# A change to a kernel

A Trainium2 kernel in Tile. Each change is traced through the code before it is run; then its result is given, and at the end why.

## The inputs

From the reference program:

~~~python
D_MODEL = 2048
BATCH = 1
SEQ = 256
DEPTH = 2
N_EVEN = (DEPTH + 1) // 2
N_ODD = DEPTH // 2
SSD_WIDTH = D_MODEL
SSD_HEAD_DIM = 64
SSD_HEADS = SSD_WIDTH // SSD_HEAD_DIM
SSD_GROUPS = 4
SSD_STATE = 128
SSD_CONV = 4
SSD_CHUNK = 256
SSD_CONV_DIM = SSD_WIDTH + 2 * SSD_GROUPS * SSD_STATE
ATT_HEADS = 16
ATT_HEAD_DIM = 128
ATT_WIDTH = ATT_HEADS * ATT_HEAD_DIM
MOBA_BLOCK = 256
MOBA_TOPK = 3
MOBA_Q_CHUNK = 64
ROPE_THETA = 500000.0
ROPE_DIM = ATT_HEAD_DIM // 4
_Z_END = SSD_WIDTH
_XBC_END = _Z_END + SSD_CONV_DIM
_DT_END = _XBC_END + SSD_HEADS
_Q_END = _DT_END + ATT_WIDTH
_K_END = _Q_END + ATT_WIDTH
_V_END = _K_END + ATT_WIDTH
IN0_WIDTH = _V_END + ATT_WIDTH
SPLITS0 = (_Z_END, _XBC_END, _DT_END, _Q_END, _K_END, _V_END)
MIX0_WIDTH = SSD_WIDTH + ATT_WIDTH
S5_WIDTH = D_MODEL
S5_GROUP = 16
S5_GROUPS = S5_WIDTH // S5_GROUP
S5_STATE = 64
S5_SCAN_CHUNK = 128
S5_C_STD = 0.5
DEEPNORM_ALPHA = (2 * DEPTH) ** 0.25
DEEPNORM_BETA = (8 * DEPTH) ** -0.25
~~~

The reference program's inputs, by name, type and shape:

~~~text
x: float32 [1, 256, 2048]
in0_w: float32 [1, 2048, 13344]
conv_w: float32 [1, 4, 3072]
conv_b: float32 [1, 3072]
dt_bias: float32 [1, 32]
a_log: float32 [1, 32]
ssd_d: float32 [1, 32]
ssd_norm_g: float32 [1, 2048]
out0_w: float32 [1, 4096, 2048]
in1_w: float32 [1, 2048, 4096]
s5_lam_re: float32 [1, 128, 64]
s5_lam_im: float32 [1, 128, 64]
s5_log_dt: float32 [1, 128]
s5_b_re: float32 [1, 128, 64, 16]
s5_b_im: float32 [1, 128, 64, 16]
s5_c_re: float32 [1, 128, 16, 64]
s5_c_im: float32 [1, 128, 16, 64]
s5_d: float32 [1, 2048]
glu_w: float32 [1, 2048, 4096]
out1_w: float32 [1, 2048, 2048]
ln_g: float32 [2, 2048]
ln_b: float32 [2, 2048]
~~~

## The kernel

This version passes the check below. Parts that the changes do not touch are left out, as marked.

~~~python
import math
from collections import deque
from contextlib import ExitStack
import numpy as np
import concourse.bass as bass
from concourse import mybir
F32 = mybir.dt.float32
F32R = mybir.dt.float32r
AF = mybir.ActivationFunctionType
OP = mybir.AluOpType
PSUM = bass.MemoryType.PSUM
DRAM = bass.MemoryType.DRAM
P = 128
S = 256
D = 2048
KT = D // P
UK = 2
CU = KT // UK
# ... lines 19 to 25 stand in the diff
NEG = -1e30
SCALE = 128.0 ** -0.5
MAGIC = 12582912.0
PI_C1 = 6.28125
PI_C2 = float(np.float16(2 * math.pi - PI_C1))
PI_C3 = 2 * math.pi - PI_C1 - PI_C2
PI_LIM = 3.1415925
# ... lines 33 to 35 left out
CONST = {}
PARAM = {}
def _fields(table, spec):
    at = 0
# ... lines 40 to 43 left out
NCONST = _fields(CONST, [("ident", 128), ("causal", 256), ("tril", 128), ("smask", 4),
# ... lines 45 to 47 left out
def _constants():
    c = np.zeros((P, NCONST), np.float32)
    def put(name, a):
        lo, hi = CONST[name]
        c[: a.shape[0], lo:hi] = a.reshape(a.shape[0], -1)
    i = np.arange(P)
    put("ident", np.eye(P, dtype=np.float32))
# ... lines 55 to 74 left out
def _blocks(w0, w1, order):
    w0, w1 = (w.reshape(KT // 2, 2, P, 512)[order] for w in (w0, w1))
    pairs = [[w0[:, 0], w1[:, 1]], [w0[:, 1], w1[:, 0]]]
    return np.stack([np.concatenate(p, 2) for p in pairs], 1).reshape(-1, P, UK * 512)
def _layout(inp):
# ... lines 80 to 96 left out
    order = list(range(16, 28)) + list(range(16)) + list(range(28, 32))
    tail = list(range(16, 32)) + list(range(16))
    a["wo0"] = np.concatenate([_chunk(w[tail if c == 3 else order, :, 512 * c : 512 * c + 512].reshape(4096, 512)) for c in range(4)], 0)
# ... lines 100 to 105 left out
    blocks = [_blocks(gw[:, 512 * g : 512 * g + 512], gw[:, 2048 + 512 * g : 2560 + 512 * g], [abs(k) for k in STEPS[g]]) for g in (1, 2, 3)]
# ... lines 107 to 110 left out
    def put(name, m):
        lo, hi = PARAM[name]
        pr[: m.shape[0], lo:hi] = m.reshape(m.shape[0], -1)
# ... lines 114 to 122 left out
    def two(m):
# ... lines 124 to 141 left out
def trunk(tc, io, out):
    nc = tc.nc
    V, A, G, T = nc.vector, nc.scalar, nc.gpsimd, nc.tensor
    count = [0]
    def nm(s):
        count[0] += 1
        return f"{s}_{count[0]}"
    with ExitStack() as top:
        enter = top.enter_context
        cst = enter(tc.tile_pool(name="cst", bufs=1))
        slot = enter(tc.tile_pool(name="slot", bufs=1))
        st = enter(tc.tile_pool(name="st", bufs=4))
        main = enter(tc.tile_pool(name="main", bufs=1, space=PSUM))
# ... lines 155 to 157 left out
        def C(name):
            lo, hi = CONST[name]
            return ct[:, lo:hi]
        def PR(name):
            lo, hi = PARAM[name]
            return pt[:, lo:hi]
        ident = C("ident")
# ... lines 165 to 180 left out
        line = {}
# ... lines 182 to 197 left out
        def split(n, raw, wh, wl, high=None):
# ... lines 199 to 206 left out
        def split_to(i):
            while nsplit[0] <= min(i, len(units) - 1):
# ... lines 209 to 214 left out
                raw = st.tile([P, UK, 512], F32, tag="raw", name=nm("raw"))
                if n == 0:
                    wh = st.tile([P, UK, 512], F32R, tag="wh", name=nm("wh"))
                    wl = st.tile([P, UK, 512], F32R, tag="wl", name=nm("wl"))
# ... lines 219 to 234 left out
                wh = pool.tile([P, UK, 512], F32R, tag=th, name=nm("wh"))
                wl = pool.tile([P, UK, 512], F32R, tag=tl, name=nm("wl"))
                split(n, raw, wh, wl)
        jobs = deque()
# ... lines 239 to 263 left out
        def banks():
            turnno[0] += 1
            return [main.tile([P, 512], F32, tag=f"m{turnno[0] % 2}{o}", name=nm("main")) for o in range(2)]
        def xmm(ps, o, wpair, j, hk, start, stop, cs=slice(0, 2 * S), acc=None):
            (xh, xl), k = hk
            wh, wl = wpair
            sl = slice(o * P, o * P + P)
            for i, (l, r) in enumerate(((xh, wh), (xh, wl), (xl, wh))):
                end = T.matmul((ps[o] if acc is None else acc)[:, cs], l[:, k, sl], r[:, j, cs], start=start and i == 0, stop=stop and i == 2,
                         skip_group_check=True)
            lastmm[0] = end
        def pairmm(ps, wpair, j, o, hk, start, stop, terms=(0, 1)):
# ... lines 276 to 284 left out
        def product_pairs(hl, wide=None):
            ps = wide or banks()
            nu = CU if wide else CU // 2
            for u in range(nu):
# ... lines 289 to 296 left out
                with inline(T):
                    for part in ([steps[:nj], steps[nj:]] if last else [steps]):
                        for terms, (j, o) in [(t, s) for t in ((0,), (1,)) for s in part]:
                            pairmm(ps, wpair, j, o, hl(u * nj + j), u == 0 and j == 0, last and j == nj - 1, terms)
# ... lines 301 to 303 left out
        def joined(dst, p):
            A.activation(dst, p[:, S : 2 * S], AF.Copy)
            V.tensor_tensor(dst, p[:, 0:S], dst, op=OP.add)
        def wmm(ps, u, nu, hl, wpair, late=None):
            pv = [p.rearrange("p (f n) -> p f n", n=S) for p in ps]
            wh, wl = wpair
# ... lines 310 to 312 left out
            for terms in ((0, 2), (1,)) if late else ((0, 1, 2),):
                if late and terms == (1,):
                    late()
                for j, o in steps:
                    first, end = u == 0 and j == 0, u == nu - 1 and j == UK - 1
                    (xh, xl), k = hl(u * UK + j)
                    sl = slice(o * P, o * P + P)
                    for i in terms:
                        l, r = ((wh, xh), (wh, xl), (wl, xh))[i]
                        T.matmul(pv[o // 2][:, o % 2, :], l[:, j, sl], r[:, k, :],
                                 start=first and i == 0 and o % 2 == 0, stop=end and i == 2 and o % 2 == 1,
                                 skip_group_check=True)
        def product(kind, hl, nu=CU, prelude=None, late=None):
            ps = banks()
            for u in range(nu):
# ... lines 328 to 331 left out
                if kind == "w":
                    wmm(ps, u, nu, hl, wpair, late if u == 0 else None)
                else:
                    last = u == nu - 1
                    steps = [(j, o) for o in range(2) for j in range(UK)] if last else [(j, o) for j in range(UK) for o in range(2)]
                    for j, o in steps:
                        xmm(ps, o, wpair, j, hl(u * UK + j), u == 0 and j == 0, last and j == UK - 1)
# ... lines 339 to 341 left out
        def product_pair(hl, between, after):
            pss = [banks(), banks()]
            for lo, hi in ((0, CU - 2), (CU - 2, CU)):
                for n, ps in enumerate(pss):
                    for u in range(lo, hi):
                        split_to(unit[0] + 3)
                        wpair = ready.pop(unit[0])
                        for j in range(UK):
                            for o in range(2):
                                xmm(ps, o, wpair, j, hl(u * UK + j), u == 0 and j == 0, u == CU - 1 and j == UK - 1)
# ... lines 352 to 355 left out
                if lo == 0:
                    between()
        def product_apart(hl, nu, nk, after, mid=None, spare=None):
            ps = banks()
            for u in range(nu - nk):
                split_to(min(unit[0] + 3 + u, unit[0] + nu - u + 3))
                wpair = ready.pop(unit[0])
                for j in range(UK):
                    for o in range(2):
                        xmm(ps, o, wpair, j, hl(u * UK + j), u == 0 and j == 0, False)
# ... lines 366 to 369 left out
            for o in range(2):
                parted = 2 if spare and o == 1 else 0
                for i in range(nk - parted):
                    split_to(min(base + i + 3, base + nk + 3))
                    u = nu - nk + i
                    with ExitStack() as pin:
                        if mid and o == 1 and i == nk - 2:
                            pin.enter_context(tc.issue_after(mid().ins))
                        for j in range(UK):
                            xmm(ps, o, ready[base + i], j, hl(u * UK + j), u == 0 and j == 0, u == nu - 1 and j == UK - 1)
                    pump(nk - 1 - i)
                if parted:
# ... lines 382 to 384 left out
                    for cs, acc in ((slice(0, S), None), (slice(S, 2 * S), part)):
                        for u, j in steps:
                            xmm(ps, o, ready[base + u - nu + nk], j, hl(u * UK + j), acc is not None and (u, j) == steps[0],
                                (u, j) == steps[-1], cs, acc)
                    ps = ps + [part]
                after(ps, o)
                if o == 0:
                    drain()
# ... lines 393 to 401 stand in the diff
        G.memset(wide.bitcast(F32), 0.0)
        G.memset(idle.bitcast(F32), 0.0)
        def warm(n, z=idle):
            px, m = aux(), min(z.shape[1], P)
            for i in range(n):
                T.matmul(px[:m, 0 : z.shape[1]], z[:, 0:m], z, start=i == 0, stop=i == n - 1)
        xx = big("AB", [P, 2, KT, S], F32R)
# ... lines 409 to 417 left out
        auxp = ax.enter_context(tc.tile_pool(name="auxp", bufs=4, space=PSUM))
        with ExitStack() as l0:
            wk = l0.enter_context(tc.tile_pool(name="wk", bufs=1))
            pp = l0.enter_context(tc.tile_pool(name="pp", bufs=1))
            def a4(shape, dt=F32):
                return wk.tile(shape, dt, tag="a4", bufs=6, name=nm("a4"))
            def b3(shape):
                return wk.tile(shape, F32, tag="b3", bufs=4, name=nm("b3"))
            def c2(shape):
                return wk.tile(shape, F32, tag="c2", bufs=3, name=nm("c2"))
            def xpiece(i):
                def go():
                    f = chained if i <= FIRST else lambda e, f, *a, **kw: f(*a, **kw)
                    xr = a4([P, UK, S])
                    f(nc.sync, nc.sync.dma_start, xr, io["xt"][:, UK * i : UK * i + UK, :])
                    ks = slice(UK * i, UK * i + UK)
                    f(A, A.activation, xh[:, ks, :], xr, AF.Copy)
                    f(V, V.tensor_tensor, xl[:, ks, :], xr, xh[:, ks, :].bitcast(F32), op=OP.subtract)
                    if i == 5:
                        nc.sync.dma_start(pt, io["params"])
                return go
# ... lines 439 to 443 left out
            def xpart(k):
                xr = xr0[k]
                chained(A, A.activation, xh[:, k, :], xr, AF.Copy)
                chained(V, V.tensor_tensor, xl[:, k, :], xr, xh[:, k, :].bitcast(F32), op=OP.subtract)
# ... lines 448 to 453 left out
            def dt_mm():
                wdt = a4([P, KT, 32])
                nc.sync.dma_start(wdt, io["wdt"])
                wdp = wk.tile([P, KT, 64], F32R, tag="a4", bufs=6, name="wdp")
                A.activation(wdp[:, :, 0:32], wdt, AF.Copy)
                V.tensor_tensor(wdp[:, :, 32:64], wdt, wdp[:, :, 0:32].bitcast(F32), op=OP.subtract)
# ... lines 460 to 467 left out
            def dt_jobs():
                h = {}
                def soft1():
                    h["d"], h["e"] = ([cf0[0:32, r, 3072 + S * i : 3072 + S * i + S] for i in range(4)] for r in range(2))
                    sx, na, e, r = h["d"]
                    A.activation(na, hdt["p"][32:64, :], AF.Copy)
# ... lines 474 to 484 left out
                def series(k0, k1):
                    def go():
                        u, w2, pl, dtv = h["e"]
                        for k in range(k0, k1, -1):
                            G.tensor_scalar(pl, pl, 1.0 / (2 * k + 1), None, op0=OP.add)
                            G.tensor_tensor(pl, pl, w2 if k else u, op=OP.mult)
                    return go
# ... lines 492 to 505 left out
                def turn():
                    sx, na, e, r = h["d"]
                    u, w2, pl, dtv = h["e"]
                    px = aux()
# ... lines 510 to 517 left out
            def conv_jobs(ps, ft, f0, acc):
                def tap(f, p):
                    def go():
                        src = c2([P, S])
                        joined(src, p)
                        A.activation(acc[:, f, :], src, AF.Identity, bias=cb[:, ft + f : ft + f + 1], scale=cw[:, ft + f, 3:4])
                        for k in (2, 1, 0):
                            sh = 3 - k
                            V.scalar_tensor_tensor(acc[:, f, sh:], src[:, : S - sh], cw[:, ft + f, k : k + 1], acc[:, f, sh:],
                                                   op0=OP.mult, op1=OP.add)
# ... lines 528 to 548 left out
            def cb_job(gs):
                def go():
                    pxs = [aux() for g in gs]
                    for px, g in zip(pxs, gs):
                        T.matmul(px[:, 0:256], bT[:, g, 0:P], cT[:, g, :], start=True, stop=True)
                        T.matmul(px[:, 256:384], bT[:, g, P:S], cT[:, g, P:S], start=True, stop=True)
                    for px, g in zip(pxs, gs):
                        V.tensor_tensor(cbm[:, g, 0:128], px[:, 0:128], C("tril"), op=OP.mult)
                        A.activation(cbm[:, g, 128:256], px[:, 128:256], AF.Copy)
                        V.tensor_tensor(cbm[:, g, 256:384], px[:, 256:384], C("tril"), op=OP.mult)
# ... lines 559 to 598 left out
            def table_jobs():
# ... lines 600 to 637 left out
                def power(k, a, b):
                    def go():
                        times(*([lam[:, i, :, n] for i in range(2)] for n in (k, a, b)), 128)
# ... lines 641 to 645 left out
                def qpower(i):
                    def go():
                        times(q(i), [m[:, 128:192] for m in (wr, wi)] if i == 3 else q(i + 1), [m[:, 128:192] for m in (lr, li)], 64)
                        if i % 2 == 0:
                            nc.gpsimd.dma_start(qd[i : i + 2].rearrange("s p x -> p s x"), tb[:, i, :].rearrange("p (s x) -> p s x", s=2))
# ... lines 651 to 653 left out
            def phasor_job(b):
                def go():
                    with tc.issue_after(turns[-1].ins):
                        phasors(b)
                return go
            def phasors(b):
                sl = slice(4 * b, 4 * b + 4)
                cs, p0, p1 = (c2([P, 2, 4, 64]) for _ in range(3))
# ... lines 662 to 676 left out
            def block_jobs(b):
# ... lines 678 to 712 left out
                def ets():
# ... lines 714 to 722 left out
                    for r in range(2):
                        dst = wb[b][:, 512 + 256 * r : 768 + 256 * r].rearrange("(h n) x -> n h x", h=2)
# ... lines 725 to 783 left out
            def head_jobs(k):
# ... lines 785 to 825 left out
                rest = lambda: None
# ... lines 827 to 835 left out
            def rms_job():
                px = aux()[:, 0:S]
# ... lines 838 to 841 left out
            def scale_job(f):
                def go():
                    for ft in (f, f + 1):
                        V.scalar_tensor_tensor(sz[:, ft, :], sz[:, ft, :], PR("normg")[:, ft : ft + 1], ssq, op0=OP.mult, op1=OP.mult)
                return go
            def sumsilu(ps, dst):
                def go():
                    for o in range(2):
                        joined(dst[:, o, :], ps[o])
                    A.activation(dst, dst, AF.Silu)
# ... lines 852 to 863 left out
            def rope_jobs(dst):
                def rot(i, ps):
                    def go():
                        q = dst[:, 2 * i : 2 * i + 2, :]
                        tm = b3([64, 2, S])
                        for o in range(2):
                            joined(q[:, o, :], ps[o])
                        V.tensor_tensor(tm[0:32], q[32:64], sinb[32:64], op=OP.mult)
                        V.tensor_tensor(tm[32:64], q[0:32], sinb[0:32], op=OP.mult)
                        V.tensor_tensor(q[0:64], q[0:64], cosb, op=OP.mult)
                        turns.append(G.tensor_tensor(q[0:64], q[0:64], tm, op=OP.add))
# ... lines 875 to 877 left out
            def attn_jobs(g, qT, kT, v, sg):
                for hp in range(2):
                    hold = {}
                    def score(i, hp=hp, hold=hold):
                        def go():
                            h = 2 * hp + i
                            if i == 0:
                                hold["sn"] = b3([P, 2, 384])
                                hold["mx"] = wk.tile([P, 4], F32, tag="mx", bufs=2, name=nm("mx"))
                                hold["sm"] = wk.tile([P, 4], F32, tag="sm", bufs=2, name=nm("sm"))
                            sn, mx, sm = hold["sn"], hold["mx"], hold["sm"]
                            px = aux()
                            T.matmul(px[:, 0:128], qT[:, h, 0:P], kT[:, h, 0:P], start=True, stop=True)
                            T.matmul(px[:, 128:384], qT[:, h, P:S], kT[:, h, :], start=True, stop=True)
                            m0, m1 = mx[:, 2 * i : 2 * i + 1], mx[:, 2 * i + 1 : 2 * i + 2]
                            V.tensor_tensor_reduce(out=sn[:, i, 0:128], in0=px[:, 0:128], in1=C("causal")[:, 128:256], scale=-SCALE,
                                                   scalar=-NEG, op0=OP.add, op1=OP.min, accum_out=m0)
                            V.tensor_tensor_reduce(out=sn[:, i, 128:384], in0=px[:, 128:384], in1=C("causal"), scale=-SCALE,
                                                   scalar=-NEG, op0=OP.add, op1=OP.min, accum_out=m1)
                            A.activation(sn[:, i, 0:128], sn[:, i, 0:128], AF.Exp, scale=-1.0, bias=m0, accum_out=sm[:, 2 * i : 2 * i + 1])
                            A.activation(sn[:, i, 128:384], sn[:, i, 128:384], AF.Exp, scale=-1.0, bias=m1,
                                         accum_out=sm[:, 2 * i + 1 : 2 * i + 2])
                        return go
                    def turn(hold=hold):
# ... lines 902 to 912 left out
                        for i in (1, 0):
                            A.activation(pT[:, i, :], pxs[i][:, 0:384], AF.Copy)
                    def pv(hp=hp, hold=hold):
                        pT = hold["pT"]
                        px = aux()
                        for i in range(2):
                            h = 2 * hp + i
                            hs = slice(h * P, h * P + P)
                            po = px[:, i * S : i * S + S]
# ... lines 922 to 929 left out
                        V.tensor_tensor(sv, px.rearrange("p (i n) -> p i n", i=2), sv, op=OP.mult)
                        A.activation(ybh[:, f : f + 2, :], sv, AF.Copy)
                        V.tensor_tensor(ybl[:, f : f + 2, :], sv, ybh[:, f : f + 2, :].bitcast(F32), op=OP.subtract)
                    jobs.extend([score(0), score(1), turn, pv])
            for g in range(4):
# ... lines 935 to 940 left out
                jobs.extend([lambda ps=ps, v=v, t=t: A.activation(v[:, t, :], ps[t], AF.Copy) for t in range(2)])
                if g == 0:
                    finish()
                    back.append(rms_job)
                    back.extend([scale_job(2 * f) for f in range(8)])
                    for b in range(16):
                        back.extend(block_jobs(b) + [phasor_job(b)])
                    goal[0] = unit[0] + 13 * CU + 6 * CU
                sg = a4([P, 4, S])
                for i in range(2):
                    ps = product_pairs(xpair)
                    jobs.append(sumsilu(ps, sg[:, 2 * i : 2 * i + 2, :]))
# ... lines 953 to 955 left out
            def ya_job(i):
                def go():
                    fs = slice(4 * i, 4 * i + 4)
                    A.activation(yah[:, fs, :], sz[:, fs, :], AF.Copy)
                    V.tensor_tensor(yal[:, fs, :], sz[:, fs, :], yah[:, fs, :].bitcast(F32), op=OP.subtract)
                return go
            for i in range(4):
                jobs.insert(3 * i, ya_job(i))
# ... lines 964 to 972 left out
            def res0(xr, ps, j, ts):
                t0, t1 = ts[0], ts[-1] + 1
                nc.sync.dma_start(xr[:, t0:t1, :], io["xn"][j][:, t0:t1, :])
                for t in ts:
                    dst = x1[0][:, t, 512 * j : 512 * j + 512]
                    V.scalar_tensor_tensor(dst, xr[:, t, :], ALPHA, ps[t], op0=OP.mult, op1=OP.add)
                    V.bn_stats(st0[:, t, j, :], dst)
            ps = product("x", mixhl, 2 * CU, prelude=lambda u: drain() if u == 4 else None)
            x1[0] = big("D", [P, 2, D])
            jobs.append(lambda ps=ps: res0(a4([P, 2, 512]), ps, 0, (0, 1)))
            for j in range(1, 3):
                ps = product("x", mixhl, 2 * CU)
                if j < 2:
                    jobs.append(lambda ps=ps, j=j: res0(a4([P, 2, 512]), ps, j, (0, 1)))
# ... lines 987 to 995 left out
        with ExitStack() as lt:
            tp = lt.enter_context(tc.tile_pool(name="tp", bufs=1))
            keep[0], keep[1] = tp, range(unit[0] + 2 * CU - NKEEP, unit[0] + 2 * CU)
            jobs.append(lambda ps=ps: res0(tp.tile([P, 2, 512], F32, tag="xr", name="xr2"), ps, 2, (0, 1)))
            x1n = x1[0]
            x1t = {}
            tail = {}
            base = keep[1][-1] + 1
            for i in range(4):
                room[base + 4 + i] = keep[1][i]
            def turn(t, f0):
                if not x1t:
                    x1t["p"] = big("CF", [P, 2, KT, S], F32R)
# ... lines 1009 to 1015 stand in the diff
                vt = tail[t, f0] = tp.tile([P, 4, P], F32, tag="vt", bufs=2, name=nm("vt"))
                for i in range(4):
                    f = f0 + i
                    g, b = PR("ln0g")[:, f : f + 1], PR("ln0b")[:, f : f + 1]
                    if engine is V:
                        chained(V, V.tensor_scalar, vt[:, i, :], px[:, i * P : i * P + P], g, b, op0=OP.mult, op1=OP.add)
# ... lines 1022 to 1029 stand in the diff
                xr = tp.tile([P, 2, 512], F32, tag="xr", name=nm("xr"))
                nc.sync.dma_start(xr[:, t : t + 1, :], io["xn"][3][:, t : t + 1, :])
                dst = x1n[:, t, 1536:]
                chained(V, V.scalar_tensor_tensor, dst, xr[:, t, :], ALPHA, ps[t], op0=OP.mult, op1=OP.add)
                chained(V, V.bn_stats, st0[:, t, 3, :], dst)
                chained(V, V.bn_aggr, mr0[:, t, 0:2], st0[:, t, :, :].rearrange("p a b -> p (a b)"))
                chained(V, V.tensor_scalar, mr0[:, t, 2:3], mr0[:, t, 1:2], EPS, None, op0=OP.add)
                chained(A, A.activation, mr0[:, t, 2:3], mr0[:, t, 2:3], AF.Sqrt)
            def norm(t):
                chained(V, V.reciprocal, mr0[:, t, 2:3], mr0[:, t, 2:3])
                for i in range(2):
                    xv = x1n[:, t, 1024 * i : 1024 * i + 1024]
                    chained(V, V.tensor_scalar, xv, xv, mr0[:, t, 0:1], mr0[:, t, 2:3], op0=OP.subtract, op1=OP.mult)
# ... lines 1043 to 1048 left out
            def mid():
                for f in (0, 4, 8, 12):
                    end = turn(0, f)
                return end
# ... lines 1053 to 1067 left out
            x1 = x1n
            def x1hl(k):
                return (x1t["h"], x1t["l"]), k
            def x1pair(k):
                return x1t["p"], k
            def x1part(ps, t, us):
                xh, xl = x1t["h"], x1t["l"]
                sl = slice(t * P, t * P + P)
                for u in us:
                    wh, wl = ready[base + u]
                    with inline(T):
                        for j in range(UK):
                            k = u * UK + j
                            for i, (l, r) in enumerate(((xh, wh), (xh, wl), (xl, wh))):
                                end = T.matmul(ps[t], l[:, k, sl], r[:, j, :], start=k == 0 and i == 0, stop=k == KT - 1 and i == 2)
                    line[T] = end
# ... lines 1084 to 1105 left out
            line.pop(V)
            line.pop(A)
        ax.close()
        with ExitStack() as l1:
            wk = l1.enter_context(tc.tile_pool(name="wk1", bufs=2))
            scan = l1.enter_context(ExitStack())
            scanps = l1.enter_context(ExitStack())
            ws = scan.enter_context(tc.tile_pool(name="ws", bufs=2))
            sp = scanps.enter_context(tc.tile_pool(name="sp", bufs=1, space=PSUM))
            turnps = [lambda j: sp.tile([P, 2, 512], F32, tag=("dec", "enc")[j % 2], name=nm("turn"))[:, 0, :]]
            def w1(tag, shape, bufs=2, dt=F32):
                pool = ws if tag in ("ut", "um", "wt", "rt", "ys") else wk
                return pool.tile(shape, dt, tag=tag, bufs=bufs, name=nm(tag))
# ... lines 1119 to 1123 left out
            def u_first(ps):
                def go():
                    px = sp.tile([P, 2, 512], F32, tag="enc", name=nm("turn"))
                    uts = [w1("ut", [P, 2, S]) for i in range(2)]
                    for t in range(2):
                        row = w1(("p1", "p2")[t], [P, 2, 256]).rearrange("p a n -> p (a n)")
                        A.activation(row, ps[t], AF.Copy)
                        transpose4(px[:, t, :], [row[:, f * P : f * P + P] for f in range(4)])
                        pv = px[:, t, :].rearrange("p (f s c) -> p f s c", f=4, s=4)
                        for i in range(2):
                            uv = uts[i].rearrange("p f (s t c) -> p t f s c", s=4, t=2)
                            A.activation(uv[:, t], pv[:, 2 * i : 2 * i + 2], AF.Copy)
                    for i in range(2):
                        u_store(uts[i], 0, i)
                return go
            def u_sum(ps, ut):
                for o in range(2):
                    dst = folded(ut[:, o, :])
# ... lines 1142 to 1161 left out
            def ssm(b):
# ... lines 1163 to 1175 left out
                def enc():
                    px = d["x"] = sp.tile([P, 2, 512], F32, tag="enc", name=nm("enc"))
# ... lines 1178 to 1185 left out
                def turned(src):
                    p1, p2 = w1("p1", [P, 2, 256]), w1("p2", [P, 2, 256])
# ... lines 1188 to 1194 left out
                    return p1, p2
                def rec1():
                    p1, p2 = turned(None)
                    V.tensor_tensor(p1[:, 0], p1[:, 0], p2[:, 1], op=OP.add)
                    V.tensor_tensor(p1[:, 1], p1[:, 1], p2[:, 0], op=OP.subtract)
                    d["p"] = p1
                def rec2():
                    rt = d["rt"].rearrange("p a c -> p (a c)")
                    gt = d["g"] = w1("gt", [P, 2, 256])
                    for r in range(2):
                        V.tensor_tensor_scan(gt[:, r, :], rt, d["p"][:, r, :], 0.0, op0=OP.mult, op1=OP.add)
                    p1, p2 = turned(gt)
                    V.tensor_tensor(gt[:, 0], p1[:, 0], p2[:, 1], op=OP.subtract)
                    V.scalar_tensor_tensor(gt[:, 1], p1[:, 1], -1.0, p2[:, 0], op0=OP.mult, op1=OP.subtract)
                def dec():
                    wt, u, gt = d["w"], um[b // 2], d["g"]
                    py = d["y"] = sp.tile([P, 2, 512], F32, tag="dec", name=nm("dec"))
                    for q in range(2):
                        for part in range(3):
                            for e, i, at in tiles:
                                a = 2 * q + e
                                rows = slice(64 * at, 64 * at + 64)
                                o = py[64 * e : 64 * e + 64, at, q * 64 : q * 64 + 64]
                                if part == 0:
                                    rhs = u[rows, 8 + 2 * b2 + q, :] if e else u[rows, 4 * b2 + a, :]
                                    T.matmul(o, wt[rows, 1024 + 64 * a : 1088 + 64 * a], rhs, start=True, stop=False)
                                else:
                                    k = 512 + 256 * (part - 1) + 64 * (2 * i + q)
                                    n = 64 * (2 * i + q)
                                    T.matmul(o[:, 1:64], wt[rows, k : k + 64], gt[rows, part - 1, n : n + 63], start=False, stop=part == 2)
                def act():
                    if b2 == 0:
                        ysd[0] = w1("ys", [P, 2, 4, 64], 1)
# ... lines 1228 to 1230 left out
                    if b2 == 1:
                        dst = yd[j][16 * h : 16 * h + 16].rearrange("(i q e) a c -> e a i q c", i=2, e=2)
                        for i in range(2):
                            nc.gpsimd.dma_start(dst[0, :, i], ys[0:64, i])
                            nc.gpsimd.dma_start(dst[1, :, 1 - i], ys[64:128, i])
# ... lines 1236 to 1243 left out
            def y_load(j):
                y5[j] = [w1("ut", [P, 2, S]) for i in range(2)]
                for i in range(2):
                    nc.gpsimd.dma_start(y5[j][i], halved(yd[j], i))
            def y_split(j):
# ... lines 1249 to 1251 left out
                for i, t in ((i, t) for i in range(2) for t in range(2)):
                    fs = slice(4 * j + 2 * i, 4 * j + 2 * i + 2)
                    src = y5[j][i].rearrange("p f (s t c) -> p t f s c", s=4, t=2)[:, t]
                    hv, lv = (y5[n][:, fs, P * t : P * t + P].rearrange("p f (s c) -> p f s c", s=4) for n in "hl")
                    A.activation(hv, src, AF.Copy)
                    V.tensor_tensor(lv, src, hv.bitcast(F32), op=OP.subtract)
# ... lines 1258 to 1264 left out
            sg1 = wk.tile([P, 2, D], F32, tag="sg1", bufs=1, name="sg1")
            for j in range(8):
                if j == 0:
                    jobs.append(u_first(first1))
                elif j < 4:
                    def half(ps, i, j=j):
                        ut = w1("ut", [P, 2, S])
                        u_sum(ps, ut)
                        u_store(ut, j, i)
                    for i in range(2):
                        ps = product_pairs(x1pair)
                        jobs.append(lambda ps=ps, i=i, f=half: f(ps, i))
                else:
                    ps = product("x", x1hl)
                    jobs.append(lambda ps=ps, j=j: [A.activation(sg1[:, t, 512 * j - 2048 : 512 * j - 1536], ps[t], AF.Silu) for t in range(2)])
                if j == 0:
                    back.extend([lambda fs=fs: [f() for f in fs] for t, fs in sorted(steps.items())])
                    goal[0] = unit[0] + 7*CU+10
            def y5hl(k):
                return (y5["h"], y5["l"]), k
            y2 = big("CF", [P, 2, KT, S], F32R)
            y2h, y2l = y2[:, 0], y2[:, 1]
# ... lines 1287 to 1297 stand in the diff
                def part(r, op):
                    t = row()
                    nc.gpsimd.dma_start(t, lnrow(r)[:, sl])
                    xv = x1[:, :, sl]
                    return lambda: V.tensor_tensor(xv, xv, t.unsqueeze(1).to_broadcast([P, 2, 512]), op=op)
                return [part(0, OP.mult), part(1, OP.add)]
            def row1():
                return w1("p2", [P, 2, 256]).rearrange("p a n -> p (a n)")
            def glu_jobs(ps, j):
                d = {}
                def gate():
                    sb = w1("gt", [P, 2, 256])
                    t1 = d["t"] = w1("p1", [P, 2, 256])
                    for t in range(2):
                        A.activation(sb[:, t, :], ps[t][:, 256:512], AF.Sigmoid)
                    for t in range(2):
                        V.tensor_tensor(t1[:, t, :], ps[t][:, 0:256], sb[:, t, :], op=OP.mult)
                    V.tensor_tensor(t1, t1, sg1[:, :, 256 * j : 256 * j + 256], op=OP.mult)
                jobs.extend([gate, rest, rest, lambda: turned_in(2 * j, [d["t"][:, o, :] for o in range(2)])])
            def y2hl(k):
                return (y2h, y2l), k
            NF = len(FAST)
            more = {}
            def scanned():
# ... lines 1322 to 1324 left out
                more["p"] = l1.enter_context(tc.tile_pool(name="gp", bufs=1, space=PSUM))
                set0 = more["s"] = 1 - turnno[0] % 2
                turnps[0] = lambda j: main.tile([P, 512], F32, tag=f"m{1 - set0}{1 - j % 2}" if j else f"m{set0}1", name=nm("turn"))
                more["f"] = l1.enter_context(tc.tile_pool(name="fa", bufs=1)).tile([P, 2, NF, 2, 2, P], F32R, name="forms")
                more["x"] = l1.enter_context(tc.tile_pool(name="fx", bufs=1))
                jobs.extend([f for n in range(NF) for f in form_jobs(n)])
            def form_jobs(n):
                h = {}
# ... lines 1333 to 1339 stand in the diff
                    x = h["x"]
                    a11, a12, a21, a22 = x[:, 0, 0], x[:, 1, 0], x[:, 0, 1], x[:, 1, 1]
                    V.tensor_tensor(a22, a21, a22, op=OP.add)
                    V.tensor_tensor(a21, a11, a21, op=OP.subtract)
                    V.tensor_tensor(a11, a22, a11, op=OP.subtract)
                    V.tensor_tensor(a12, a12, a11, op=OP.subtract)
                def parts():
                    hv, lv = (flat(more["f"][:, i, n]) for i in range(2))
                    A.activation(hv, flat(h["x"]), AF.Copy)
                    V.tensor_tensor(lv, flat(h["x"]), hv.bitcast(F32), op=OP.subtract)
                return [whole, sums, parts]
            product_pair(y5hl, scanned, glu_jobs)
            forms, fx, gp, set0 = more["f"], more["x"], more["p"], more["s"]
            def fast_unit(raws, second):
                def go(n):
                    raw = st.tile([P, UK, 512], F32, tag="raw", name=nm("raw"))
                    lastraw[0] = nc.sync.dma_start(raw.rearrange("p k n -> p (k n)"), units[n])
                    if not second:
                        wh, wl = (st.tile([P, UK, 512], F32R, tag=t, name=nm(t)) for t in ("wh", "wl"))
# ... lines 1359 to 1365 stand in the diff
                    V.tensor_tensor(tb[:, 0, :], ta[:, 1, :], ra[:, 0, :], op=OP.add)
                    V.tensor_tensor(tb[:, 1, :], raw[:, 0, :], tb[:, 0, :], op=OP.subtract)
                    got = [(wh, wl)]
                    A.activation(wh[:, 0, :], raw[:, 0, :], AF.Copy)
                    V.tensor_tensor(wl[:, 0, :], raw[:, 0, :], wh[:, 0, :].bitcast(F32), op=OP.subtract)
                    for t, pool, bufs in ((ta, fx, 2), (tb, st, 4)):
                        th, tl = (pool.tile([P, UK, 512], F32R, tag=tag, bufs=bufs, name=nm(tag)) for tag in ("wh", "wl"))
                        high = A.activation(th, t, AF.Copy)
                        low = V.tensor_tensor(tl, t, th.bitcast(F32), op=OP.subtract)
                        got.append((th, tl))
                    splits[n] = (high, low)
# ... lines 1377 to 1391 stand in the diff
                def act(k, t):
# ... lines 1393 to 1427 stand in the diff
                        count[name] += 1
                def used(i, k):
                    unit[0] += 1
                    if extra:
                        run(extra.popleft())
                    pump(2 * (CU - 1 - i) + 1 - k)
                for i, (pair, fast) in enumerate(zip(map(abs, STEPS[g]), kinds)):
# ... lines 1435 to 1437 left out
                    if fast:
                        a, (b, ta, tb) = ready.pop(unit[0]), ready.pop(unit[0] + 1)
                        n = FAST.index(pair)
# ... lines 1441 to 1444 left out
                        for name, xv, w in sorted(parts, key=lambda p: "1357264".index(p[0])):
# ... lines 1446 to 1448 left out
                    else:
# ... lines 1450 to 1461 left out
                        else:
                            plain(i, x, [p for two in zip(pa, pb) for p in two])
                            used(i, 0)
                            split_to(unit[0] + 3)
                    if i == f1:
                        middle()
                        run(middle1)
# ... lines 1469 to 1475 stand in the diff
                    raws = [None]
                    for k in range(2):
                        if pair < 0:
                            special[base + 16 * g - 16 + 2 * i + k] = fast_unit(raws, k)
            for g in (1, 2, 3):
                glu_group(g)
            jobs.extend(residual(0, row1) + residual(1, row1))
            first2 = product("x", y2hl)
        with ExitStack() as l2:
            tp = l2.enter_context(tc.tile_pool(name="tp2", bufs=1))
            tpp = l2.enter_context(tc.tile_pool(name="tpp", bufs=1, space=PSUM))
# ... lines 1487 to 1490 left out
            def res1(ps, j, t):
                dst = x1[:, t, 512 * j : 512 * j + 512]
                V.scalar_tensor_tensor(dst, dst, ALPHA, ps[t], op0=OP.mult, op1=OP.add)
                V.bn_stats(st1[:, t, j, :], dst)
            for j in range(3):
                if j == 1:
                    for i in (2, 3):
                        jobs.extend(residual(i, lambda: tp.tile([P, 512], F32, tag="row", bufs=2, name=nm("row"))))
                ps = product("x", y2hl, prelude=lambda u: split_to(unit[0] + 3 + u) if j == 2 else None) if j else first2
                for t in range(2):
                    jobs.append(lambda ps=ps, j=j, t=t: res1(ps, j, t))
            def whole(t):
# ... lines 1503 to 1507 left out
                def piece(i):
                    def go():
                        sl = slice(576 * i, min(576 * i + 576, D))
                        xv = x1[:, t, sl]
                        if i == 3:
                            A.activation(xv, xv, AF.Identity, bias=mr[:, 3:4], scale=mr[:, 2:3])
                            G.tensor_tensor(xv, xv, gb1[:, 0, sl], op=OP.mult)
                            G.tensor_tensor(xv, xv, gb1[:, 1, sl], op=OP.add)
                        else:
                            V.scalar_tensor_tensor(xv, xv, mr[:, 0:1], gb1[:, 0, sl], op0=OP.subtract, op1=OP.mult)
                            V.scalar_tensor_tensor(xv, xv, mr[:, 2:3], gb1[:, 1, sl], op0=OP.mult, op1=OP.add)
                        (nc.sync if i % 2 else nc.scalar).dma_start(out[t * P : t * P + P, sl], xv)
                    return go
# ... lines 1521 to 1525 left out
            def scaled_row(i):
                def go():
                    sl = slice(NB * i, NB * i + NB)
                    A.activation(gn[:, i, :], gb1[:, 0, sl], AF.Copy, scale=-1.0)
                    V.tensor_tensor(xg[:, i, :], x1[:, 1, sl], gb1[:, 0, sl], op=OP.mult)
                return go
            def last():
# ... lines 1533 to 1540 left out
                pf = [tpp.tile([P, 512], F32, name=f"tail{i}")[:, 0:NB] for i in range(2)]
                for i in range(2):
                    T.matmul(pf[i], ident, xg[:, i, :], start=True, stop=False)
# ... lines 1544 to 1551 left out
                first = A.activation(dg[:, 0, :], ident, AF.Copy, scale=mr[:, 0:1])
                with tc.issue_after(first.ins):
                    root = A.activation(mr[:, 3:4], mr[:, 2:3], AF.Sqrt)
                with tc.issue_after(root.ins):
                    A.activation(dg[:, 1, :], ident, AF.Copy, scale=mr[:, 3:4])
                sls = [slice(2 * NB + sum(NV[:i]), 2 * NB + sum(NV[: i + 1])) for i in range(len(NV))]
                def centre(i):
                    xv = x1[:, t, sls[i]]
                    then(V.scalar_tensor_tensor, xv, xv, mr[:, 0:1], gb1[:, 0, sls[i]], op0=OP.subtract, op1=OP.mult)
# ... lines 1561 to 1601 left out
~~~

## The check

Each version is built for the chip and then run in the instruction-level simulator with its race detector on. The run must end, and the outputs must be finite and agree with the reference within bounds. A version can fail by a data race, a semaphore race, a deadlock, NaN or inf, wrong values, a read of memory that it has not written, or a refusal by the build. The simulator fills memory that was never written with NaN and refuses most reads of bytes that still belong to an earlier tile. Tile gives a tile its slot at its first write; tiles of one tag take their slots in the order in which the code first writes them, while other ready work may be reordered; a deadlock over slots is found when the kernel is built.

## Change 1, to the kernel above

~~~diff
--- before.py
+++ after.py
@@ -19,7 +19,7 @@
 ALPHA = 4.0 ** 0.25
 NKEEP = 6
 FAST = [2, 3, 4]
-STEPS = {1: [0, 1, 5, -2, 4, 6, -3, 7], 2: [0, 1, 5, -2, 6, -3, -4, 7], 3: [0, 1, 5, -2, 4, 6, -3, 7]}
+STEPS = {1: [0, 1, -2, 5, -3, 6, -4, 7], 2: [0, 1, 5, -2, 4, 6, -3, 7], 3: [0, 1, -2, 5, -3, 6, -4, 7]}
 WARM0 = 10
 FIRST = 3
 EPS = 1e-5
@@ -393,9 +393,10 @@
             for i in range(nk):
                 ready.pop(base + i)
             unit[0] += nk
-        def transpose4(dst, srcs):
+        def transpose4(dst, srcs, order=None):
             for i, s in enumerate(srcs):
-                end = T.transpose(dst[:, i * P : i * P + P], s, ident)
+                d = dst[:, i * P : i * P + P]
+                end = T.transpose(d.rearrange(order, s=4) if order else d, s, ident)
             return end
         idle = cst.tile([P, 64], F32R, name="idle")
         wide = big("D", [P, 512], F32R)
@@ -1009,7 +1010,7 @@
                     x1t["h"], x1t["l"] = x1t["p"][:, 0], x1t["p"][:, 1]
                 px = tail[t, f0] = aux()
                 with inline(T):
-                    end = line[T] = transpose4(px, [x1n[:, t, f * P : f * P + P] for f in range(f0, f0 + 4)])
+                    end = line[T] = transpose4(px, [x1n[:, t, f * P : f * P + P] for f in range(f0, f0 + 4)], "p (s c) -> p c s")
                 return end
             def shifted(t, f0, engine=A):
                 px = tail[t, f0]
@@ -1022,8 +1023,8 @@
                     else:
                         chained(A, A.activation, vt[:, i, :], px[:, i * P : i * P + P], AF.Identity, bias=b, scale=g)
             def parted(t, f0):
-                pv = tail[t, f0].rearrange("p f (c s) -> p f s c", s=4)
-                hv, lv = (x1t[n][:, f0 : f0 + 4, P * t : P * t + P].rearrange("p f (s c) -> p f s c", s=4) for n in "hl")
+                pv = tail[t, f0]
+                hv, lv = (x1t[n][:, f0 : f0 + 4, P * t : P * t + P] for n in "hl")
                 chained(A, A.activation, hv, pv, AF.Copy)
                 return lambda: chained(V, V.tensor_tensor, lv, pv, hv.bitcast(F32), op=OP.subtract)
             def sums(ps, t):
@@ -1287,11 +1288,10 @@
             def turned_in(f0, rows):
                 px = turnps[0](f0 // 2)
                 with tc.issue_after(lastmm[0].ins):
-                    transpose4(px, [rows[o][:, f * P : f * P + P] for f in range(2) for o in range(2)])
-                pv = px.rearrange("p (f s c) -> p f s c", f=4, s=4)
-                ho, lo = (y[:, f0 : f0 + 2, :].rearrange("p f (t c s) -> p (f t) s c", t=2, s=4) for y in (y2h, y2l))
-                A.activation(ho, pv, AF.Copy)
-                V.tensor_tensor(lo, pv, ho.bitcast(F32), op=OP.subtract)
+                    transpose4(px, [rows[o][:, f * P : f * P + P] for f in range(2) for o in range(2)], "p (c s) -> p s c")
+                ho, lo = (y[:, f0 : f0 + 2, :].rearrange("p f n -> p (f n)") for y in (y2h, y2l))
+                A.activation(ho, px, AF.Copy)
+                V.tensor_tensor(lo, px, ho.bitcast(F32), op=OP.subtract)
             rest = lambda: None
             def residual(j, row):
                 sl = slice(512 * j, 512 * j + 512)
@@ -1333,7 +1333,7 @@
                 def flat(m):
                     return m.rearrange("p f t n -> p (f t n)")
                 def whole():
-                    h["x"] = more["x"].tile([P, 2, 2, P], F32, tag="bh", bufs=2, name=nm("fsum"))
+                    h["x"] = more["x"].tile([P, 2, 512], F32, tag="gb", bufs=1, name=nm("fsum"))[:, 0, :].rearrange("p (f t n) -> p f t n", f=2, t=2)
                     hv, lv = (y5[m][:, 2 * FAST[n] : 2 * FAST[n] + 2, :].rearrange("p k n -> p (k n)") for m in "hl")
                     V.tensor_tensor(flat(h["x"]), hv.bitcast(F32), lv.bitcast(F32), op=OP.add)
                 def sums():
@@ -1359,7 +1359,7 @@
                         raws[0] = raw
                         split(n, raw, wh, wl)
                         return
-                    wh, wl = (fx.tile([P, 1, 512], F32R, tag=t, bufs=2, name=nm(t)) for t in ("bh", "bl"))
+                    wh, wl = (fx.tile([P, 1, 512], F32R, tag=t, bufs=1, name=nm(t)) for t in ("bh", "bl"))
                     ra = raws[0]
                     ta, tb = (fx.tile([P, 2, 512], F32, tag="mix", bufs=2, name=nm("mix")) for _ in range(2))
                     V.tensor_tensor(ta, ra, raw[:, 1:2, :].to_broadcast([P, 2, 512]), op=OP.subtract)
@@ -1377,15 +1377,20 @@
                     ready[n] = got
                     nsplit[0] += 1
                 return go
-            tags = {"x": f"m{set0}0", "1": f"m{set0}1", "5": "g3", "6": f"m{1 - set0}0", "7": f"m{1 - set0}1", "2": "g0", "3": "g1", "4": "g2"}
+            tags = {"5": f"m{set0}0", "1": f"m{set0}1", "6": f"m{1 - set0}0", "7": f"m{1 - set0}1"}
             def glu_group(g, extra=()):
                 ps, extra = {}, deque(extra)
                 kinds = [k < 0 for k in STEPS[g]]
                 f1 = max(i for i in range(CU) if kinds[i])
                 def mm(name, x, w, last):
                     start = name not in ps
-                    if start:
-                        ps[name] = (main if tags[name][0] == "m" else gp).tile([P, 512], F32, tag=tags[name], name=nm("main" if tags[name][0] == "m" else "more"))
+                    if start and name in tags:
+                        ps[name] = main.tile([P, 512], F32, tag=tags[name], name=nm("main"))
+                    elif start:
+                        two = "24" if name in "24" else "3x"
+                        if two not in ps:
+                            ps[two] = gp.tile([P, 2, 512], F32, tag=f"g{two}", name=nm("more"))
+                        ps[name] = ps[two][:, two.index(name), :]
                     (xh, xl), (wh, wl) = x, w
                     for i, (l, r) in enumerate(((xh, wh), (xh, wl), (xl, wh))):
                         lastmm[0] = T.matmul(ps[name], l, r, start=start and i == 0, stop=last and i == 2, skip_group_check=True)
@@ -1393,35 +1398,24 @@
                     return [y5[n][:, k, t * P : t * P + P] for n in "hl"]
                 def sub(w, j):
                     return [m[:, j, :] for m in w]
-                t = {}
-                def tile(tag):
-                    return w1(tag, [P, 2, 256]).rearrange("p a n -> p (a n)")
+                ga, gb = sg1[:, :, 0:512], fx.tile([P, 2, 512], F32, tag="gb", bufs=1, name=nm("gb"))
                 def middle():
-                    t["1"], t["3"] = tile("p1"), tile("gt")
-                    A.activation(t["1"], ps["1"], AF.Copy)
-                    t["2"] = tile("p1")
+                    A.activation(ga[:, 0, :], ps["1"], AF.Copy)
                 def middle1():
-                    V.tensor_tensor(t["2"], ps["6"], t["1"], op=OP.add)
-                    V.tensor_tensor(t["3"], t["2"], ps["5"], op=OP.subtract)
+                    V.tensor_tensor(gb[:, 0, :], ps["6"], ga[:, 0, :], op=OP.add)
+                    V.tensor_tensor(ga[:, 1, :], ps["7"], gb[:, 0, :], op=OP.add)
                 def middle2():
-                    t["4"] = tile("gt")
-                    V.tensor_tensor(t["2"], t["2"], ps["7"], op=OP.add)
-                    V.tensor_tensor(t["4"], t["2"], ps["5"], op=OP.subtract)
+                    for o in range(2):
+                        V.tensor_tensor(gb[:, o, :], gb[:, 0, :] if o == 0 else ga[:, 1, :], ps["5"], op=OP.subtract)
                 def end():
-                    V.tensor_tensor(t["4"], ps["x"], t["4"], op=OP.add)
-                    A.activation(t["4"], t["4"], AF.Sigmoid)
-                    V.tensor_tensor(t["3"], ps["3"], t["3"], op=OP.add)
-                    A.activation(t["3"], t["3"], AF.Sigmoid)
-                    V.tensor_tensor(t["1"], ps["2"], t["1"], op=OP.add)
-                    V.tensor_tensor(t["2"], ps["4"], t["2"], op=OP.add)
-                def gate(o):
-                    def go():
-                        y, s = t["12"[o]], t["34"[o]]
-                        V.tensor_tensor(s, s, sg1[:, o, 512 * g : 512 * g + 512], op=OP.mult)
-                        V.tensor_tensor(y, y, s, op=OP.mult)
-                    return go
+                    V.tensor_tensor(gb, ps["3x"], gb, op=OP.add)
+                    A.activation(gb, gb, AF.Sigmoid)
+                    V.tensor_tensor(ga, ps["24"], ga, op=OP.add)
+                def gate():
+                    V.tensor_tensor(gb, gb, sg1[:, :, 512 * g : 512 * g + 512], op=OP.mult)
+                    V.tensor_tensor(ga, ga, gb, op=OP.mult)
                 def half(i):
-                    return lambda: turned_in(4 * g + 2 * i, [t["12"[o]][:, 256 * i : 256 * i + 256] for o in range(2)])
+                    return lambda: turned_in(4 * g + 2 * i, [ga[:, o, 256 * i : 256 * i + 256] for o in range(2)])
                 def plain(i, x, unit_parts):
                     for name, k, w in unit_parts:
                         mm(name, x[k, int(name in "4x")], w, i == CU - 1 and count[name] == 1)
@@ -1469,7 +1463,7 @@
                         run(middle2)
                     used(i, 1)
                 end()
-                jobs.extend([gate(0), gate(1), half(0), rest, half(1)])
+                jobs.extend([gate, rest, half(0), half(1)])
             base = unit[0]
             for g in (1, 2, 3):
                 for i, pair in enumerate(STEPS[g]):
~~~

### Trace

1. Hunks in order.
- `STEPS`: group 1 is now 0,1,-2,5,-3,6,-4,7. Group 2 is 0,1,5,-2,4,6,-3,7. Group 3 equals group 1.
- `transpose4`: optional `order`, giving a permuted 3-D PSUM output view.
- `turn`/`parted`: the token permutation moves from the reader to the transpose.
- `turned_in`: the same move, with flat `px` into `y2`.
- `whole`: fsum moves from tag `bh` to `gb`, [P,2,512], bufs 1.
- `fast_unit`: `bh`/`bl` go from bufs 2 to 1.
- `tags`: "5" takes m{set0}0. 2,4 share a two-bank tile `g24`, and 3,x share `g3x`.
- `middle`..`gate`: temporaries become `ga` (sg1 columns 0:512) and `gb`.
- `jobs.extend`: four entries, not five.

2. `STEPS`. `_blocks` takes `[abs(k) for k in STEPS[g]]`, so the weight order follows the list, and `x` is taken by `pair`. Each list is a permutation of 0..7. Negatives are only 2,3,4, all in `FAST`. `f1` is 6 in all three, as before.
Is a special unit already split before `special[...]` is set? The last printed `split_to(unit[0] + 3)` of `product_pair` has unit base-1, hence reaches base+2. The first fast pair of group 1 is units base+4, base+5, beyond that.

3. Are the forms written before use? The worst case leaves all 9 form jobs plus two sets of 4 glu jobs, 17 in all. `used` pumps with 15,14,...; the body of `pump` is left out, and its arguments spread the jobs over the remaining calls. Four calls precede i=2 (form 0 needs 3 jobs), eight precede i=4 (6 jobs), twelve precede i=6 (9 jobs). At about one job per call every form is ready.

4. Permutation in `turn`. For "p (s c) -> p c s" with s=4, streamed token n=4c+s lands at column 32s+c. Previously the column was n, and `(c s) -> s c` sent 4c+s to 32s+c. Token 0→0, 5→33, 127→127 both ways. `shifted` between them uses per-partition g,b, which do not care about column order. `parted` then has [P,4,P] on both sides.

5. Permutation in `turned_in`. "p (c s) -> p s c" puts n=32s+c at 4c+s. The old destination `(t c s) -> s c` did exactly that. n=33→5 in both. Sources run f outer, o inner, matching `(f n)` with n=(t, token). `px` is [P,512], and `ho` merges contiguous dimensions to [P,512].

6. Is the strided transpose output legal? Each output is 128 fp32 elements inside one bank. The pairing problem that the Trainium skill's PSUM page describes concerns 1- or 2-byte elements only; these are F32. Non-contiguous columns cost time. Each transpose covers all 128 columns of its slice, so every column read has been written. Whether the builder compares a 3-D output with a 2-D input is not shown; the element counts agree.

7. PSUM space. Main has four one-bank tags. `gp` had g0..g3, four banks; now two tags of 4 KiB, four banks. The total is still 8. `two.index(name)`: "2"→0, "4"→1, "3"→0, "x"→1, one bank each, so a `start` in one bank does not clear the partner's bits. The keys "24" and "3x" in `ps` do not collide with single-character names.

8. Reads of [P,2,512] across two banks: the Trainium skill's advanced engine page states trn2 can read several PSUM banks in one instruction. Each `V.tensor_tensor` has one PSUM operand: `ps["3x"]` with `gb`, `ps["24"]` with `ga`. That is within the rule.

9. Arithmetic. ga0=p1; gb0=p6+p1; ga1=p7+p6+p1. middle2: gb0=gb0-p5, then gb1=ga1-p5. End: gb0+=p3, gb1+=px, ga0+=p2, ga1+=p4. The old t3,t4,t1,t2 give the same four sums. `middle1` now reads 7 earlier, yet only fast steps write 1,5,6,7, and it runs at i=f1=6.

10. `ga` overlays sg1 columns 0:512. Groups read 512g onward, g=1..3, from 512. The only other readers are the two `glu_jobs` gates. Could gate j=1 be traced after `middle`? It is job 14 of 17 in the worst count with no form run earlier; two jobs go in each of the first two calls, then one per call. That gives 14 after twelve calls, 16 with both calls of i=6. Where those calls fall relative to `middle` is in unseen lines, but the four product units after `scanned` come before group 1 and a pump there removes forms. Margin appears present.

11. SBUF in `fx`. Old bh and bl: 2 slots × 2048 B each, 8192 B. New: 2×2048 plus gb 4096, 8192 B. Growth is zero.

12. One `bh` slot. In group 1 the pairs occupy units 4-5, 8-9, 12-13. Unit 9 at lookahead 3 is split at unit 6, after pair 4-5. Even an earlier trace would make the write wait for matmuls that do not need it. Group 2 uses 6-7 and 12-13. No fast pairs are adjacent now.

13. One `gb` slot. fsum 0,1,2 each end at `parts`, before the next `whole`. Group 1's first write is at `middle1`, i=6, after form 2 is consumed. Group g+1 writes it after group g's gate job.

14. Can the turn tiles deadlock? `half(0)` has j=2g, tag m{1-set0}1, that of "7"; `half(1)` takes that of "6". Were a half traced after "7" of the next group, its slot would wait for `middle1`, while `middle1` writes `ga` that the half reads: a cycle. Next-group jobs are gate, rest, half(0), half(1). Group 3's first fast step is i=2, preceded by exactly four `used` calls. With four jobs and at least one per call, the halves are traced first. Group 2 has six calls. The change to four jobs closes this, on a pump that rounds up.

15. Group 1's own turned tiles (tags "1" and "6") may be traced after i=2's products. They read `d["t"]` in p1, not `ga`, and the gates that release the product banks need only two p1 and two gt slots, which groups no longer use. No cycle forms.

16. After group 3, `first2` takes `banks()` in set0, holding old "5" and "1", both read by the middles. The halves use the other set. half(1) is job 4 of 8, ahead of the k=12..15 reads at u=6 and 7.

17. Weighing: arithmetic, permutations, banks and bytes all agree. The riskiest new access is `ga` under single-buffered reuse with the turn banks; `jobs.extend([gate, rest, half(0), half(1)])` against four calls before i=2 closes it. What remains is the unseen `pump` and the 3-D transpose output. A pass is forecast.

Verdict before the run: it passes the check (chance of passing: 77 in 100).

### Result

The version passed the check.

## Why change 1 passed

A near version deadlocked:

~~~text
DeadlockException: Deadlock detected!
Tile p2_2055_12421 (needed by I-12422, InstDMACopy from kernel.py::1300) is waiting for a slot of tag 'p2' of pool 'wk1' (bufs=2); all of that tag's slots are held by p2_2053_12417, p2_2054_12419.
Tile turn_2007_12196 (needed by I-12197, InstMatmult from kernel.py::399) is waiting for a slot of tag 'm10' of pool 'main' (bufs=1); all of that tag's slots are held by main_2006_12189.
Tile main_2057_12425 (needed by I-12433, InstMatmult from kernel.py::272) is waiting for a slot of tag 'm00' of pool 'main' (bufs=1); all of that tag's slots are held by main_2004_12178.
[cut]
~~~

From that version to this one:

~~~diff
--- before.py
+++ after.py
@@ -1334,5 +1334,5 @@
                     return m.rearrange("p f t n -> p (f t n)")
                 def whole():
-                    h["x"] = more["x"].tile([P, 2, 2, P], F32, tag="bh", bufs=1, name=nm("fsum"))
+                    h["x"] = more["x"].tile([P, 2, 512], F32, tag="gb", bufs=1, name=nm("fsum"))[:, 0, :].rearrange("p (f t n) -> p f t n", f=2, t=2)
                     hv, lv = (y5[m][:, 2 * FAST[n] : 2 * FAST[n] + 2, :].rearrange("p k n -> p (k n)") for m in "hl")
                     V.tensor_tensor(flat(h["x"]), hv.bitcast(F32), lv.bitcast(F32), op=OP.add)
@@ -1464,5 +1464,5 @@
                     used(i, 1)
                 end()
-                jobs.extend([gate, rest, rest, half(0), half(1)])
+                jobs.extend([gate, rest, half(0), half(1)])
             base = unit[0]
             for g in (1, 2, 3):
~~~

The easiest place to break is the hand-over from one GLU group to the next. `half(1)` of group g transposes `ga` into a turn tile of tag `m{1 - set0}0`, the bank that `tags` gives to product "6". Group 3 first writes "6" at i = 2, because `STEPS` puts -2 there, after four `used` calls. With `jobs.extend([gate, rest, half(0), half(1)])` and one job per call, `half(1)` is traced before that write, so it gets the bank first.

The near version had a second `rest`, five jobs, so `half(1)` was left over. Its message shows `turn_2007_12196` waiting for 'm10', held by `main_2006_12189`. The printed code fits this: `first2` waits for 'm00', so `set0` is 0 and 'm10' is the bank of "6". That it is group 3 is likely from the tile numbers.

The holder is freed by `middle1`, which reads `ps["6"]` and `ga[:, 0, :]`. `middle` must first overwrite `ga[:, 0, :]`, and that write waits for the transposes of `half(1)`: a cycle. The waits for 'm00' and 'p2' are likely consequences.

The rule is the stated slot order: tiles of one tag are first written in code order. The other difference, fsum's move to `gb`, has no tag in the printed part of the message.

The trace in hindsight. The forecast was right. Step 14 decided it: it names the turn tile, the bank of "6", `middle1` and `ga` as a cycle, and counts four jobs against four `used` calls before i = 2. The near version's message confirms that cycle with five jobs. Steps 3, 10 and 14 rested on the body of `pump`, which is left out. The pass settles for the build and simulator that the 3-D transpose output is accepted, that the forms are ready in time, and that one `gb` slot and one `bh` slot suffice. It says nothing about the chip.

To carry over. When a deferred job takes a PSUM tag that the next loop group also uses and reads a buffer that group overwrites, count the queued jobs, placeholders included, against the pump calls before that group's first write of the tag.
